# A change to a kernel

A Trainium2 kernel in Tile for eight cores. Each change is traced through the code before it is run; then its result is given, and at the end why.

## The inputs

From the reference program:

~~~python
D_MODEL = 1024
BATCH = 1
SEQ = 2048
DEPTH = 1
N_META = 16
N_HEADS = 16
HEAD_DIM = 64
D_ATTN = N_HEADS * HEAD_DIM
D_CONV = D_MODEL
CONV_K = 31
Q_BLOCK = 128
LN_EPS = 1e-5
DEEPNORM_ALPHA = (2.0 * DEPTH) ** 0.25
DEEPNORM_BETA = (8.0 * DEPTH) ** -0.25
SPLITS = (D_ATTN, D_ATTN, D_ATTN,
          D_ATTN,
          D_CONV, D_CONV,
          D_CONV,
          D_MODEL, D_MODEL)
D_IN = sum(SPLITS)
kernel_name = "stickbreak_conformer_gated_hybrid"
_first_inputs = setup_float32
_narrow_inputs = setup_float32
~~~

The reference program's inputs, by name, type and shape, before any split over the cores:

~~~text
x: bfloat16 [1, 2048, 1024]
meta_tokens: bfloat16 [16, 1024]
emb_ln_g: bfloat16 [1024]
emb_ln_b: bfloat16 [1024]
w_in: bfloat16 [1, 1024, 9216]
dw_w: bfloat16 [1, 31, 1024]
dw_b: bfloat16 [1, 1024]
conv_ln_g: bfloat16 [1, 1024]
conv_ln_b: bfloat16 [1, 1024]
w_attn_out: bfloat16 [1, 1024, 1024]
w_conv_out: bfloat16 [1, 1024, 1024]
w_out: bfloat16 [1, 1024, 1024]
post_ln_g: bfloat16 [1, 1024]
post_ln_b: bfloat16 [1, 1024]
~~~

## The kernel

This version passes the check below.

~~~python
import concourse.bass as bass
from concourse import mybir
AF = mybir.ActivationFunctionType
ALU = mybir.AluOpType
BF = mybir.dt.bfloat16
F32 = mybir.dt.float32
ET = mybir.EngineType
GROUPS = [list(range(8))]
ALPHA = 2.0 ** 0.25
AHI = 1.1875
EPS = 1e-5
SW = 512
def input_shard_spec():
    c8 = ("core_a", "core_b", "hbm")
    return {"dw_w": (None, None, c8), "dw_b": (None, c8)}
def segments(t):
    nb = t + 1
    if t == 15:
        return [(12, 4, False), (8, 4, False), (4, 4, False), (1, 3, False), (0, 1, True)]
    ns = (128 * nb + 16 + 511) // 512
    out, hi = [], nb
    for i in range(ns):
        n = (hi + ns - i - 1) // (ns - i)
        out.append((hi - n, n, i == ns - 1))
        hi -= n
    return out
def kernel(tc, ins, outs):
    nc = tc.nc
    x, out = ins["x"], outs[0]
    w_in = ins["w_in"]
    pid = nc.sync.partition_id()
    with (
        tc.tile_pool(name="const", bufs=1) as cp,
        tc.tile_pool(name="big", bufs=1) as bp,
        tc.tile_pool(name="wk", bufs=2) as wk,
        tc.tile_pool(name="zp", bufs=2, space=bass.MemoryType.PSUM) as zp,
        tc.tile_pool(name="ap", bufs=1, space=bass.MemoryType.PSUM) as app,
        tc.tile_pool(name="fp", bufs=2, space=bass.MemoryType.PSUM) as fp,
        tc.manual_schedule(engines={ET.PE, ET.DVE, ET.Activation, ET.Pool, ET.SP}),
    ):
        xt = wk.tile([128, 2, 1024], BF, name="xt", tag="f4k", bufs=2)
        def load_x(c):
            nc.sync.dma_start(
                out=xt[64 * (c % 2):64 * (c % 2) + 64, c // 2, :],
                in_=x[0, bass.ds(pid * 64 + 512 * c, 64), :])
        load_x(0)
        load_x(1)
        prow = cp.tile([64, 128], BF, name="prow")
        nc.sync.dma_start(out=prow[0:8, :], in_=ins["emb_ln_g"][:].rearrange("(r p) -> r p", p=128))
        nc.sync.dma_start(out=prow[8:16, :], in_=ins["emb_ln_b"][:].rearrange("(r p) -> r p", p=128))
        load_x(2)
        load_x(3)
        mt = wk.tile([16, 1024], BF, name="mt", tag="b2k", bufs=4)
        nc.sync.dma_start(out=mt[:], in_=ins["meta_tokens"][:, :])
        wv = w_in[0].rearrange("(k p) n -> p k n", p=128)
        wp = [bp.tile([128, 8, 128], BF, name="wp%d" % s) for s in range(6)]
        def load_wp(s):
            nc.sync.dma_start(out=wp[s][:], in_=wv[:, :, bass.ds(pid * 128 + 1024 * s, 128)])
        for s in (1, 0, 2):
            load_wp(s)
        ident = cp.tile([128, 128], BF, name="ident")
        nc.gpsimd.memset(ident[:], 0.0)
        nc.gpsimd.affine_select(out=ident[:], in_=ident[:], pattern=[[-1, 128]], compare_op=ALU.not_equal, fill=1.0, base=0, channel_multiplier=1)
        nhalf = cp.tile([128, 1], F32, name="nhalf")
        nc.gpsimd.memset(nhalf[:], -0.5)
        ones_s = [cp.tile([128, 2, SW + 1], F32, name="s%d" % i) for i in range(3)]
        for t in ones_s:
            nc.gpsimd.memset(t[:, :, SW:SW + 1], 1.0)
        selA = cp.tile([128, 2, 128], BF, name="selA")
        mneg = cp.tile([128, 2, 128], BF, name="mneg")
        nc.gpsimd.memset(selA[:], 0.0)
        nc.gpsimd.memset(mneg[:], 0.0)
        for g in range(2):
            for h in range(2):
                v = selA[64 * h:64 * h + 64, g, :]
                nc.gpsimd.affine_select(out=v, in_=v, pattern=[[-1, 128]], compare_op=ALU.not_equal, fill=1.0, base=64 * g, channel_multiplier=1)
        for g in range(2):
            for h in range(2):
                v = mneg[64 * h:64 * h + 64, g, :]
                nc.gpsimd.affine_select(out=v, in_=v, pattern=[[-1, 128]], compare_op=ALU.is_gt, fill=-1.0e9, base=64 * g, channel_multiplier=1)
        i32 = cp.tile([128, 32], BF, name="i32")
        nc.gpsimd.memset(i32[:], 0.0)
        for sh in range(4):
            nc.gpsimd.affine_select(out=i32[:], in_=i32[:], pattern=[[-1, 32]], compare_op=ALU.not_equal, fill=1.0, base=-32 * sh, channel_multiplier=1)
        zer = cp.tile([128, SW + 1], F32, name="zer")
        nc.vector.memset(zer[:], 0.0)
        oinv = cp.tile([128, 128], BF, name="oinv")
        nc.vector.memset(oinv[:], 1.0 / 1024.0)
        ones = cp.tile([128, 128], BF, name="ones")
        nc.vector.memset(ones[:], 1.0)
        wsel = cp.tile([128, 4, 8], BF, name="wsel")
        nc.vector.memset(wsel[:], 0.0)
        vS = bp.tile([128, 17, 128], BF, name="vS")
        nc.vector.memset(vS[:, 16, :], 0.0)
        ihl = cp.tile([128, 2, 128], BF, name="ihl")
        nc.vector.tensor_scalar(ihl[:, 0, :], ident[:], AHI, None, ALU.mult)
        nc.vector.tensor_scalar(ihl[:, 1, :], ident[:], ALPHA - AHI, None, ALU.mult)
        pd = cp.tile([128, 2, 128], F32, name="pd")
        idf = wk.tile([128, 128], F32, name="idf")
        nc.vector.tensor_scalar(idf[:], ident[:], 0.5, None, ALU.mult)
        for e, sgn in ((0, 1.0), (1, -1.0)):
            nc.vector.tensor_scalar(pd[:, e, 0:64], idf[:, 64:128], sgn, None, ALU.mult)
            nc.vector.tensor_scalar(pd[:, e, 64:128], idf[:, 0:64], sgn, None, ALU.mult)
            nc.vector.tensor_tensor(pd[:, e, :], pd[:, e, :], idf[:], ALU.add)
        def veps(var_ap, p):
            ve = wk.tile([128, 1], F32, name="ve", bufs=3)
            nc.vector.tensor_scalar(ve[:p], var_ap, EPS, None, ALU.add)
            return ve
        def rpow(ve, p):
            rs = wk.tile([128, 1], F32, name="rs", bufs=3)
            nc.gpsimd.tensor_tensor(rs[:p], ve[:p], nhalf[:p], ALU.pow)
            return rs
        def rstd(var_ap, p):
            return rpow(veps(var_ap, p), p)
        ptp = fp.tile([128, 16], BF, name="ptp", tag="f")
        nc.tensor.transpose(ptp[:], prow[0:16, :], ident[0:16, 0:16])
        egb = cp.tile([128, 16], F32, name="egb")
        nc.scalar.activation(egb[:], ptp[:], AF.Copy)
        hTl = bp.tile([128, 4, 8, 64], BF, name="hTl")
        hmT = bp.tile([128, 8, 16], BF, name="hmT")
        hg = [bp.tile([128, 8, 512], BF, name="hg%d" % c, tag="k8", bufs=6) for c in range(4)]
        src = [xt[:, 0, :], xt[:, 1, :], mt[:]]
        rows = [128, 128, 16]
        mvs, ves, rss, tps = [None] * 3, [None] * 3, [None] * 3, [None] * 3
        def ln_bn(i):
            p = rows[i]
            st = wk.tile([128, 2, 6], F32, name="st", bufs=3)
            nc.vector.bn_stats(st[:p, 0, :], src[i][:, 0:512])
            nc.vector.bn_stats(st[:p, 1, :], src[i][:, 512:1024])
            mvs[i] = wk.tile([128, 2], F32, name="mv", bufs=3)
            nc.vector.bn_aggr(mvs[i][:p], st[:p])
            ves[i] = veps(mvs[i][:p, 1:2], p)
            rss[i] = rpow(ves[i], p)
        def ln_x(i):
            p = rows[i]
            xn = wk.tile([128, 1024], BF, name="xn", tag="b2k", bufs=4)
            nc.vector.tensor_scalar(xn[:p], src[i], mvs[i][:p, 0:1], rss[i][:p, 0:1], ALU.subtract, ALU.mult)
            ps = tps[i] = zp.tile([128, 2, 4, 256], BF, name="z")
            for k in range(8):
                nc.tensor.transpose(ps[:, k % 2, k // 2, :p], xn[:p, 128 * k:128 * k + 128], ident[:p, :p])
        def ln_out(i):
            p = rows[i]
            for k in range(8):
                v = tps[i][:, k % 2, k // 2, :p]
                if i < 2:
                    v, dst = v.rearrange("p (a i) -> p a i", a=2), hTl[:, 2 * i:2 * i + 2, k, :]
                else:
                    dst = hmT[:, k, :]
                if k % 2 == 0:
                    nc.vector.tensor_scalar(dst, v, egb[:, k:k + 1], egb[:, 8 + k:9 + k], ALU.mult, ALU.add)
                else:
                    nc.scalar.activation(dst, v, AF.Identity, scale=egb[:, k:k + 1], bias=egb[:, 8 + k:9 + k])
        ln_bn(0)
        ln_bn(1)
        ln_x(0)
        ln_out(0)
        ln_x(1)
        ln_bn(2)
        with tc.collective(replica_groups=GROUPS, shared_outs=[t[:] for t in hg], sems=4, stream="hg") as cc:
            incs = []
            for hf in range(2):
                if hf == 1:
                    ln_out(1)
                    ln_x(2)
                    ln_out(2)
                for c in (2 * hf, 2 * hf + 1):
                    incs.append(cc.remote_dma_broadcast_einops(
                        hg[c][:], hTl[:, c, :, :].rearrange("p k i -> p (k i)"),
                        remote_sem=cc.sems[c], repeat="R p f -> S p R f"))
            for c in range(4):
                cc.wait_inc(cc.sems[c], incs[c], acquire=[hg[c][:]])
        for si in (3, 5, 4):
            nc.vector.tensor_copy(wp[si][:, 0, 0:1], hTl[:, 2, 6, 0:1])
            load_wp(si)
        nc.sync.dma_start(out=prow[32:40, :], in_=ins["conv_ln_g"][0].rearrange("(r p) -> r p", p=128))
        nc.sync.dma_start(out=prow[40:48, :], in_=ins["conv_ln_b"][0].rearrange("(r p) -> r p", p=128))
        nc.sync.dma_start(out=prow[48:49, :], in_=ins["dw_b"][:, :])
        for sh in range(4):
            b0 = 1 if sh == 3 else 0
            r0 = 2 - sh + 4 * b0
            for g in range(4):
                nc.sync.dma_start(
                    out=wsel[32 * sh:32 * sh + 32, g, b0:8],
                    in_=ins["dw_w"][0, r0:31:4, 32 * g:32 * g + 32].rearrange("b c -> c b"),
                    allow_slow_non_contiguous=True)
        pgb = []
        for nm in ("post_ln_g", "post_ln_b"):
            t = cp.tile([128, 512], BF, name=nm + "_t")
            for n in range(2):
                nc.sync.dma_start(out=t[64 * n:64 * n + 64, :], in_=ins[nm][0, 512 * n:512 * n + 512].partition_broadcast(64))
            pgb.append(t)
        cgb = cp.tile([128, 17], F32, name="cgb")
        wd = cp.tile([128, 4, 8, 32], BF, name="wd")
        def conv_consts():
            ptc = fp.tile([128, 17], BF, name="ptc", tag="f")
            nc.tensor.transpose(ptc[:], prow[32:49, :], ident[32:49, 32:49])
            nc.scalar.activation(cgb[:], ptc[:], AF.Copy)
            for g in range(4):
                nc.vector.tensor_tensor(
                    wd[:, g], i32[:].unsqueeze(1).to_broadcast([128, 8, 32]),
                    wsel[:, g, :].unsqueeze(2).to_broadcast([128, 8, 32]), ALU.mult)
        wts = {}
        def wload(name, src):
            ts = []
            for i in range(2):
                t = bp.tile([128, 8, 512], BF, name=name, tag="k8", bufs=6)
                nc.sync.dma_start(out=t[:], in_=src[:, :, 512 * i:512 * i + 512])
                ts.append(t)
            wts[name] = lambda k, c0, n: ts[c0 // 512][:, k, c0 % 512:c0 % 512 + n]
        W0 = {"zc": 6144, "ga": 7168, "gc": 8192}
        def load_w0(name):
            wload(name, wv[:, :, W0[name]:W0[name] + 1024])
        def load_sq(name, key):
            wload(name, ins[key][0].rearrange("(k p) n -> p k n", p=128))
        kT = bp.tile([128, 16 + 2048], BF, name="kT")
        qT, szas, uTs, u4s = {}, {}, {}, {}
        def hv(c):
            return hg[c][:].rearrange("p r (k i) -> p r k i", k=8)
        def proj(ps, s, rhs):
            for k in range(8):
                nc.tensor.matmul(ps, lhsT=wp[s][:, k, :], rhs=rhs(k), start=(k == 0), stop=(k == 7))
        rhm = lambda k: hmT[:, k, :]
        def w1_k(c):
            v = hv(c)
            p = fp.tile([128, 512], F32, name="pk", tag="f")
            proj(p[:], 1, lambda k: v[:, :, k, :])
            nc.scalar.activation(kT[:, 16 + 512 * c:528 + 512 * c], p[:], AF.Copy)
            if c == 0:
                p = fp.tile([128, 16], F32, name="pkm", tag="f")
                proj(p[:], 1, rhm)
                nc.scalar.activation(kT[:, 0:16], p[:], AF.Copy)
        def w1_q(c):
            v = hv(c)
            p = fp.tile([128, 512], F32, name="pq", tag="f")
            proj(p[:], 0, lambda k: v[:, :, k, :])
            q = bp.tile([128, 512], BF, name="qT", bufs=3)
            nc.scalar.activation(q[:], p[:], AF.Copy)
            qT[c] = q
        def w1_v(c):
            v = hv(c)
            p = fp.tile([128, 4, 128], F32, name="pv", tag="f")
            for i in range(4):
                for k in range(8):
                    for e in range(2):
                        nc.tensor.matmul(p[64 * e:64 * e + 64, i, :], lhsT=v[:, 2 * i + e, k, :], rhs=wp[2][:, k, :],
                                         start=(k == 0), stop=(k == 7), tile_position=(0, 64 * e), skip_group_check=True)
            nc.scalar.activation(vS[:, 4 * c:4 * c + 4, :], p[:], AF.Copy)
            if c == 0:
                p = fp.tile([16, 128], F32, name="pvm", tag="f")
                for k in range(8):
                    nc.tensor.matmul(p[:], lhsT=hmT[:, k, :], rhs=wp[2][:, k, :], start=(k == 0), stop=(k == 7))
                nc.scalar.activation(vS[0:16, 16, :], p[:], AF.Copy)
        def w1_z(c):
            v = hv(c)
            p = fp.tile([128, 512], F32, name="pz", tag="f")
            proj(p[:], 3, lambda k: v[:, :, k, :])
            sg = wk.tile([128, 512], BF, name="sg", tag="b1k", bufs=6)
            nc.scalar.activation(sg[:], p[:], AF.Sigmoid)
            za = wk.tile([128, 512], BF, name="za", tag="b1k", bufs=6)
            nc.scalar.activation(za[:], p[:], AF.Copy)
            sza = bp.tile([128, 512], BF, name="sza", bufs=4)
            nc.vector.tensor_tensor(sza[:], za[:], sg[:], ALU.mult)
            szas[c] = sza
        def w1_g(c):
            v = hv(c)
            p = fp.tile([128, 512], F32, name="pg", tag="f")
            proj(p[:], 5, lambda k: v[:, :, k, :])
            sg = wk.tile([128, 512], BF, name="sgg", tag="b1k", bufs=6)
            nc.scalar.activation(sg[:], p[:], AF.Sigmoid)
            return sg
        def w1_u(c, sg):
            v = hv(c)
            p = fp.tile([128, 512], F32, name="pu", tag="f")
            proj(p[:], 4, lambda k: v[:, :, k, :])
            ur = wk.tile([128, 512], BF, name="ur", tag="b1k", bufs=6)
            nc.scalar.activation(ur[:], p[:], AF.Copy)
            uT = bp.tile([128, 544], BF, name="uT", bufs=2)
            uTs[c] = uT
            if c == 0:
                pm = fp.tile([128, 2, 16], F32, name="pum", tag="f")
                proj(pm[:, 0, :], 5, rhm)
                proj(pm[:, 1, :], 4, rhm)
                sgm = wk.tile([128, 16], BF, name="sgm")
                nc.scalar.activation(sgm[:], pm[:, 0, :], AF.Sigmoid)
                nc.vector.memset(uT[:, 0:16], 0.0)
                nc.vector.tensor_tensor(uT[:, 16:32], pm[:, 1, :], sgm[:], ALU.mult)
            else:
                nc.vector.tensor_copy(uT[:, 0:32], uTs[c - 1][:, 512:544])
            nc.vector.tensor_tensor(uT[:, 32:544], ur[:], sg[:], ALU.mult)
            u4 = bp.tile([128, 4, 540], BF, name="u4", bufs=2)
            u4s[c] = u4
            for s in range(4):
                for g in range(4):
                    nc.sync.dma_start(out=u4[32 * s:32 * s + 32, g, :], in_=uT[32 * g:32 * g + 32, 4 - s:544 - s])
        later = []
        def a2a(dst, src):
            with tc.collective(replica_groups=GROUPS, shared_outs=[dst], sems=1, stream="a2a") as cc:
                inc = cc.remote_dma_broadcast_einops(dst, src, remote_sem=cc.sems[0], rearrange="R p S f -> S p R f")
                cc.wait_inc(cc.sems[0], inc, acquire=[dst])
        crecv = [bp.tile([128, 2, 8, 64], BF, name="crecv%d" % i) for i in range(2)]
        def conv(c):
            ps = fp.tile([128, 512], F32, name="pc", tag="f")
            for b in range(8):
                for g in range(4):
                    nc.tensor.matmul(ps[32 * g:32 * g + 32, :], lhsT=wd[:, g, b, :], rhs=u4s[c][:, g, 4 * b:4 * b + 512],
                                     start=(b == 0), stop=(b == 7), tile_position=(0, 32 * g))
            cs = wk.tile([128, 8, 64], BF, name="csend", tag="b1k", bufs=6)
            nc.scalar.activation(cs[:].rearrange("p r i -> p (r i)"), ps[:], AF.Identity, bias=cgb[:, 16:17])
            later.append(lambda: a2a(crecv[c // 2][:, c % 2, :, :], cs[:]))
        orecv = [bp.tile([128, 8, 64], BF, name="orecv%d" % c) for c in range(4)]
        cnt = [0]
        chunk_o, chunk_os = {}, {}
        class Unit:
            def __init__(self, t, si, nsegs, b0, nb, meta, prev):
                self.t, self.c, self.si, self.last = t, t // 4, si, si == nsegs - 1
                self.n = 128 * nb + (16 if meta else 0)
                self.k0 = 0 if meta else 16 + 128 * b0
                self.slots = ([(0, 16)] if meta else []) + [((16 if meta else 0) + 128 * i, b0 + i) for i in range(nb)]
                self.prev = prev
                self.ql = slice(128 * (t % 4), 128 * (t % 4) + 128)
            def scores(self):
                n, diag = self.n, self.si == 0
                z = self.z = zp.tile([128, 2, 512], F32, name="z")
                for h in range(2):
                    nc.tensor.matmul(z[:, h, 0:n], lhsT=qT[self.c][64 * h:64 * h + 64, self.ql], rhs=kT[64 * h:64 * h + 64, self.k0:self.k0 + n],
                                     start=True, stop=not diag)
                if diag:
                    for g in range(2):
                        for h in range(2):
                            nc.tensor.matmul(z[:, h, n - 128:n], lhsT=selA[64 * h:64 * h + 64, g, :], rhs=mneg[64 * h:64 * h + 64, g, :],
                                             start=False, stop=(g == 1))
                self.s = ones_s[cnt[0] % 3]
                cnt[0] += 1
                nc.scalar.activation(self.s[:, :, SW - n:SW], z[:, :, 0:n], AF.Sigmoid, scale=-0.125)
            def sticks(self):
                n, lo = self.n, SW - self.n
                e = self.e = bp.tile([128, 2, SW + 1], F32, name="E", bufs=4)
                for h in range(2):
                    src, dst = self.s[:, h, lo:SW + 1], e[:, h, lo:SW + 1]
                    rsrc = bass.AP(src.tensor, src.offset + n, [list(src.ap[0]), [-1, n + 1]])
                    rdst = bass.AP(dst.tensor, dst.offset + n, [list(dst.ap[0]), [-1, n + 1]])
                    init = 1.0 if self.prev is None else self.prev.e[:, h, SW - self.prev.n:SW - self.prev.n + 1]
                    nc.vector.tensor_tensor_scan(rdst, rsrc, zer[:, 0:n + 1], init, ALU.mult, ALU.add)
                a = self.a = wk.tile([128, 2, 512], BF, name="a", bufs=4)
                nc.gpsimd.tensor_tensor(a[:, :, 0:n], e[:, :, lo + 1:SW + 1], e[:, :, lo:SW], ALU.subtract)
            def turn(self):
                ptr = app.tile([128, 4, 2, 128], BF, name="ptr")
                for sl, (off, blk) in enumerate(self.slots):
                    for h in range(2):
                        nc.tensor.transpose(ptr[:, sl, h, :], self.a[:, h, off:off + 128], ident[:])
                m = len(self.slots)
                self.aT = wk.tile([128, 4, 2, 128], BF, name="aT", bufs=3)
                nc.scalar.activation(self.aT[:, 0:m], ptr[:, 0:m], AF.Copy)
            def values(self):
                c, tt = self.c, self.t % 4
                if tt == 0 and self.si == 0:
                    chunk_o[c] = app.tile([128, 4, 128], F32, name="o")
                    chunk_os[c] = wk.tile([128, 8, 64], BF, name="osend", bufs=2)
                o = chunk_o[c][:, tt, :]
                m = len(self.slots)
                for sl, (off, blk) in enumerate(self.slots):
                    for h in range(2):
                        nc.tensor.matmul(o[64 * h:64 * h + 64], lhsT=vS[:, blk, 64 * h:64 * h + 64], rhs=self.aT[:, sl, h, :],
                                         start=(self.si == 0 and sl == 0), stop=(self.last and sl == m - 1),
                                         tile_position=(0, 64 * h), skip_group_check=True)
                if self.last:
                    os = chunk_os[c][:].rearrange("p r i -> p (r i)")
                    nc.vector.tensor_tensor(os[:, self.ql], o, szas[c][:, self.ql], ALU.mult)
                    if tt == 3:
                        later.append(lambda: a2a(orecv[c][:], chunk_os[c][:]))
        units = []
        for t in range(16):
            segs = segments(t)
            prev = None
            for si, (b0, nb, meta) in enumerate(segs):
                prev = Unit(t, si, len(segs), b0, nb, meta, prev)
                units.append(prev)
        gates = {}
        def w0(name):
            w = wts[name]
            g = bp.tile([128, 8, 256], BF, name=name + "g")
            gates[name] = g
            for o2 in range(4):
                ps = fp.tile([128, 2, 256], F32, name="pw0", tag="f")
                for e in range(2):
                    o = 2 * o2 + e
                    for k in range(8):
                        nc.tensor.matmul(ps[:, e, :], lhsT=w(k, 128 * o, 128), rhs=hTl[:, :, k, :],
                                         start=(k == 0), stop=(k == 7))
                dst = g[:, 2 * o2:2 * o2 + 2, :]
                if name == "zc":
                    sg = wk.tile([128, 2, 256], BF, name="sgc", tag="b1k", bufs=6)
                    nc.scalar.activation(sg[:], ps[:], AF.Sigmoid)
                    nc.scalar.activation(dst, ps[:], AF.Copy)
                    nc.vector.tensor_tensor(dst, dst, sg[:], ALU.mult)
                else:
                    nc.scalar.activation(dst, ps[:], AF.Sigmoid)
                yield 2.1
        cz = {}
        def cpath(hf):
            cr = crecv[hf]
            ps = fp.tile([128, 2, 64], F32, name="pmean", tag="f")
            for r in range(8):
                nc.tensor.matmul(ps[:], lhsT=oinv[:], rhs=cr[:, :, r, :], start=(r == 0), stop=(r == 7))
            mean = wk.tile([128, 2, 64], BF, name="mean")
            nc.scalar.activation(mean[:], ps[:], AF.Copy)
            cc = wk.tile([128, 8, 2, 64], BF, name="ccen", tag="b2k", bufs=4)
            for c2 in range(2):
                nc.vector.tensor_tensor(cc[:, :, c2, :], cr[:, c2], mean[:, c2, :].unsqueeze(1).to_broadcast([128, 8, 64]), ALU.subtract)
            sq = wk.tile([128, 8, 128], BF, name="csq", tag="b2k", bufs=4)
            ccf = cc[:].rearrange("p r a b -> p r (a b)")
            nc.vector.tensor_tensor(sq[:], ccf, ccf, ALU.mult)
            yield None
            ps2 = fp.tile([128, 1], F32, name="pvar", tag="f")
            for r in range(8):
                nc.tensor.matmul(ps2[:], lhsT=sq[:, r, :], rhs=oinv[:, 0:1], start=(r == 0), stop=(r == 7))
            rs = rstd(ps2[:], 128)
            yield None
            dg = wk.tile([128, 128], BF, name="dg")
            nc.vector.tensor_scalar(dg[:], ident[:], rs[:, 0:1], None, ALU.mult)
            ps3 = fp.tile([128, 128], F32, name="prs", tag="f")
            nc.tensor.matmul(ps3[:], lhsT=ones[:], rhs=dg[:], start=True, stop=True)
            rsb = wk.tile([128, 128], BF, name="rsb")
            nc.scalar.activation(rsb[:], ps3[:], AF.Copy)
            cb = wk.tile([128, 8, 128], BF, name="cb", tag="b2k", bufs=4)
            nc.vector.tensor_tensor(cb[:], ccf, rsb[:].unsqueeze(1).to_broadcast([128, 8, 128]), ALU.mult)
            for r in range(8):
                nc.vector.tensor_scalar(cb[:, r], cb[:, r], cgb[:, r:r + 1], cgb[:, 8 + r:9 + r], ALU.mult, ALU.add)
            sg = wk.tile([128, 8, 128], BF, name="csg", tag="b2k", bufs=4)
            nc.scalar.activation(sg[:], cb[:], AF.Sigmoid)
            t = bp.tile([128, 8, 128], BF, name="cz%d" % hf)
            nc.vector.tensor_tensor(sg[:], sg[:], cb[:], ALU.mult)
            nc.vector.tensor_tensor(t[:], sg[:], gates["zc"][:, :, 128 * hf:128 * hf + 128], ALU.mult)
            cz[hf] = t
            yield None
        yc = {}
        def yc_mm(hf):
            w = wts["co"]
            t = bp.tile([128, 8, 128], BF, name="yc%d" % hf)
            yc[hf] = t
            for o4 in range(2):
                ps = fp.tile([128, 4, 128], F32, name="pyc", tag="f")
                for e in range(4):
                    o = 4 * o4 + e
                    for k in range(8):
                        nc.tensor.matmul(ps[:, e, :], lhsT=w(k, 128 * o, 128), rhs=cz[hf][:, k, :], start=(k == 0), stop=(k == 7))
                yr = wk.tile([128, 4, 128], BF, name="yr", tag="b1k", bufs=6)
                nc.scalar.activation(yr[:], ps[:], AF.Copy)
                nc.vector.tensor_tensor(t[:, 4 * o4:4 * o4 + 4, :], yr[:], gates["gc"][:, 4 * o4:4 * o4 + 4, 128 * hf:128 * hf + 128], ALU.mult)
                yield 2.1
        def ya_mm(c):
            w = wts["ao"]
            hf, c2 = c // 2, c % 2
            ps = fp.tile([128, 8, 64], F32, name="pya", tag="f")
            for o in range(8):
                for k in range(8):
                    nc.tensor.matmul(ps[:, o, :], lhsT=w(k, 128 * o, 128), rhs=orecv[c][:, k, :], start=(k == 0), stop=(k == 7))
            t = wk.tile([128, 8, 64], BF, name="yat", tag="b1k", bufs=6)
            if c < 3:
                nc.scalar.activation(t[:], ps[:], AF.Copy)
                nc.vector.tensor_tensor(t[:], t[:], gates["ga"][:, :, 64 * c:64 * c + 64], ALU.mult)
            else:
                nc.vector.tensor_tensor(t[:], ps[:], gates["ga"][:, :, 64 * c:64 * c + 64], ALU.mult)
            h2 = wk.tile([128, 8, 64], BF, name="h2", bufs=2)
            nc.vector.tensor_tensor(h2[:], t[:], yc[hf][:, :, 64 * c2:64 * c2 + 64], ALU.add)
            return h2
        def out_mm(c, h2):
            w = wts["o"]
            ps = fp.tile([128, 4, 128], F32, name="pout", tag="f")
            for k in range(4):
                for e in range(2):
                    for n in range(2):
                        nc.tensor.matmul(ps[64 * n:64 * n + 64, k, :], lhsT=hTl[:, c, 4 * n + k, :], rhs=ihl[:, e, :],
                                         start=(k == 0 and e == 0), stop=False, tile_position=(0, 64 * n), skip_group_check=True)
            pf = ps[:].rearrange("p k f -> p (k f)")
            for k in range(8):
                for n in range(2):
                    nc.tensor.matmul(pf[64 * n:64 * n + 64, :], lhsT=h2[:, k, :], rhs=w(k, 512 * n, 512), start=False, stop=(k == 7),
                                     tile_position=(0, 64 * n), skip_group_check=True)
            if c == 3:
                return pf
            r = wk.tile([128, 512], F32, name="rsum", tag="b2k", bufs=4)
            nc.scalar.activation(r[:], pf, AF.Copy)
            return r[:]
        def out_stats(r):
            st = wk.tile([128, 6], F32, name="st1")
            nc.vector.bn_stats(st[:], r)
            mv = wk.tile([128, 2], F32, name="mv1")
            nc.vector.bn_aggr(mv[:], st[:])
            return mv
        def out_rstd(mv):
            pm = fp.tile([128, 3], F32, name="pm", tag="f")
            nc.tensor.matmul(pm[:, 0:2], lhsT=pd[:, 0, :], rhs=mv[:], start=True, stop=True)
            nc.tensor.matmul(pm[:, 2:3], lhsT=pd[:, 1, :], rhs=mv[:, 0:1], start=True, stop=True)
            m3 = wk.tile([128, 3], F32, name="m3")
            nc.vector.tensor_copy(m3[:], pm[:])
            vv = wk.tile([128, 1], F32, name="vv")
            nc.vector.scalar_tensor_tensor(vv[:], m3[:, 2:3], m3[:, 2:3], m3[:, 1:2], ALU.mult, ALU.add)
            return m3, rstd(vv[:], 128)
        ogs = {}
        def out_send(c, r, m3, rs):
            t1 = wk.tile([128, 512], F32, name="lnt", tag="b2k", bufs=4)
            ot = wk.tile([128, 512], BF, name="ot", tag="b1k", bufs=6)
            nc.vector.scalar_tensor_tensor(t1[:], r, m3[:, 0:1], pgb[0][:], ALU.subtract, ALU.mult)
            nc.vector.scalar_tensor_tensor(ot[:], t1[:], rs[:, 0:1], pgb[1][:], ALU.mult, ALU.add)
            def ship():
                if c < 2:
                    ogs[c] = bp.tile([128, 8, 512], BF, name="og", tag="k8", bufs=6)
                og = ogs[c % 2]
                with tc.collective(replica_groups=GROUPS, shared_outs=[og[:]], sems=1, stream="out") as cc:
                    inc = cc.remote_dma_broadcast_einops(og[:], ot[:], remote_sem=cc.sems[0], repeat="R p f -> S p R f")
                    cc.wait_inc(cc.sems[0], inc, acquire=[og[:]])
                for n in range(2):
                    nc.sync.dma_start(
                        out=out[0, 512 * c:512 * c + 512, 512 * n:512 * n + 512].rearrange("(r i) n -> i r n", r=8),
                        in_=og[64 * n:64 * n + 64, :, :])
            later.append(ship)
        h2s = {}
        def ya_step(c):
            h2s[c] = ya_mm(c)
            yield 2.4
        def out_tail(c, r):
            mv = out_stats(r)
            yield None
            m3, rs = out_rstd(mv)
            yield None
            out_send(c, r, m3, rs)
        def out_step(c):
            r = out_mm(c, h2s[c])
            sides.append(out_tail(c, r))
            yield 2.7
        def kqv(c):
            w1_k(c)
            yield 2.1
            w1_q(c)
            yield 2.1
            w1_v(c)
            yield 2.3
        def zug(c):
            w1_z(c)
            yield 2.1
            sg = w1_g(c)
            yield 2.1
            w1_u(c, sg)
            yield 2.2
        def one(f, cost):
            f()
            yield cost
        sides = []
        def fill0():
            yield from zug(0)
            load_w0("zc")
            yield from kqv(1)
        def fill1():
            yield from zug(1)
            yield from one(conv_consts, 0.1)
            load_w0("gc")
            yield from kqv(2)
            yield from one(lambda: conv(0), 2.4)
            yield from zug(2)
        def fill2():
            yield from kqv(3)
            yield from zug(3)
            load_w0("ga")
            yield from one(lambda: conv(1), 2.4)
            yield from w0("zc")
            load_sq("co", "w_conv_out")
            sides.append(cpath(0))
            yield from one(lambda: conv(2), 2.4)
            yield from w0("gc")
            load_sq("ao", "w_attn_out")
            yield from one(lambda: conv(3), 2.4)
        def fill3():
            yield from yc_mm(0)
            for i, v in enumerate(w0("ga")):
                if i == 2:
                    sides.append(cpath(1))
                yield v
            load_sq("o", "w_out")
            yield from ya_step(0)
            yield from ya_step(1)
            yield from yc_mm(1)
            yield from out_step(0)
            yield from out_step(1)
        def flush():
            while later:
                later.pop(0)()
        class Filler:
            def __init__(self, gen):
                self.g, self.debt = gen, 0.0
            def slot(self, cost):
                for side in list(sides):
                    if next(side, "end") == "end":
                        sides.remove(side)
                self.debt += cost
                while self.debt > 0:
                    v = next(self.g, None)
                    if v is None:
                        return
                    self.debt -= v
            def rest(self):
                for _ in self.g:
                    pass
        for _ in kqv(0):
            pass
        costs = [13.2, 22.0, 38.5, 26.0]
        pairs = [units[i:i + 2] for i in range(0, len(units), 2)]
        fills = [fill0, fill1, fill2, fill3]
        filler, cur = Filler(fill0()), 0
        need = [sum(u.n for u in units if u.c == c) for c in range(4)]
        for m in range(len(pairs) + 2):
            new = pairs[m] if m < len(pairs) else []
            mid = pairs[m - 1] if 1 <= m <= len(pairs) else []
            old = pairs[m - 2] if m >= 2 else []
            flush()
            for u in new:
                if u.c != cur:
                    filler.rest()
                    cur = u.c
                    filler = Filler(fills[cur]())
                u.scores()
            for u in old:
                u.values()
            for u in new:
                u.sticks()
            share = sum(costs[u.c] * u.n / need[u.c] for u in new)
            parts = max(1, len(mid))
            for u in mid:
                u.turn()
                filler.slot(share / parts)
            if not mid:
                filler.slot(share)
            if m == len(pairs) - 1:
                filler.rest()
        flush()
        for c in (2, 3):
            h2s[c] = ya_mm(c)
            r = out_mm(c, h2s[c])
            m3, rs = out_rstd(out_stats(r))
            out_send(c, r, m3, rs)
            flush()
        while sides:
            filler.slot(0)
            flush()
~~~

## The check

Each version is built for the chip and then run in the instruction-level simulator with its race detector on. The run must end, and the outputs must be finite and agree with the reference within bounds. A version can fail by a data race, a semaphore race, a deadlock, NaN or inf, wrong values, a read of memory that it has not written, or a refusal by the build. The simulator fills memory that was never written with NaN and refuses most reads of bytes that still belong to an earlier tile. Tile gives a tile its slot at its first write; tiles of one tag take their slots in the order in which the code first writes them, while other ready work may be reordered; a deadlock over slots is found when the kernel is built.

## Change 1, to the kernel above

~~~diff
--- before.py
+++ after.py
@@ -1,5 +1,6 @@
 import concourse.bass as bass
 from concourse import mybir
+from concourse.libnrt import PhysicalAddress, get_dma_mask_from_physical, logical_to_physical_core_id
 AF = mybir.ActivationFunctionType
 ALU = mybir.AluOpType
 BF = mybir.dt.bfloat16
@@ -130,48 +131,51 @@
             mvs[i] = wk.tile([128, 2], F32, name="mv", bufs=3)
             nc.vector.bn_aggr(mvs[i][:p], st[:p])
             ves[i] = veps(mvs[i][:p, 1:2], p)
-            rss[i] = rpow(ves[i], p)
         def ln_x(i):
             p = rows[i]
             xn = wk.tile([128, 1024], BF, name="xn", tag="b2k", bufs=4)
             nc.vector.tensor_scalar(xn[:p], src[i], mvs[i][:p, 0:1], rss[i][:p, 0:1], ALU.subtract, ALU.mult)
             ps = tps[i] = zp.tile([128, 2, 4, 256], BF, name="z")
-            for k in range(8):
+            for k in (0, 2, 4, 6, 1, 3, 5, 7):
                 nc.tensor.transpose(ps[:, k % 2, k // 2, :p], xn[:p, 128 * k:128 * k + 128], ident[:p, :p])
         def ln_out(i):
             p = rows[i]
             for k in range(8):
                 v = tps[i][:, k % 2, k // 2, :p]
-                if i < 2:
-                    v, dst = v.rearrange("p (a i) -> p a i", a=2), hTl[:, 2 * i:2 * i + 2, k, :]
-                else:
-                    dst = hmT[:, k, :]
-                if k % 2 == 0:
-                    nc.vector.tensor_scalar(dst, v, egb[:, k:k + 1], egb[:, 8 + k:9 + k], ALU.mult, ALU.add)
-                else:
-                    nc.scalar.activation(dst, v, AF.Identity, scale=egb[:, k:k + 1], bias=egb[:, 8 + k:9 + k])
+                pieces = [(v[:, 64 * a:64 * a + 64], hTl[:, 2 * i + a, k, :]) for a in range(2)] if i < 2 else [(v, hmT[:, k, :])]
+                for v, dst in pieces:
+                    if k % 2 == 0:
+                        nc.vector.tensor_scalar(dst, v, egb[:, k:k + 1], egb[:, 8 + k:9 + k], ALU.mult, ALU.add)
+                    else:
+                        nc.scalar.activation(dst, v, AF.Identity, scale=egb[:, k:k + 1], bias=egb[:, 8 + k:9 + k])
+        def wp_after(si, c):
+            nc.vector.tensor_copy(wp[si][:, 0, 0:1], hTl[:, c, 6, 0:1])
+            load_wp(si)
         ln_bn(0)
+        rss[0] = rpow(ves[0], 128)
         ln_bn(1)
+        rss[1] = rpow(ves[1], 128)
         ln_x(0)
         ln_out(0)
         ln_x(1)
-        ln_bn(2)
         with tc.collective(replica_groups=GROUPS, shared_outs=[t[:] for t in hg], sems=4, stream="hg") as cc:
             incs = []
             for hf in range(2):
                 if hf == 1:
                     ln_out(1)
-                    ln_x(2)
-                    ln_out(2)
+                    wp_after(3, 2)
+                    ln_bn(2)
                 for c in (2 * hf, 2 * hf + 1):
                     incs.append(cc.remote_dma_broadcast_einops(
                         hg[c][:], hTl[:, c, :, :].rearrange("p k i -> p (k i)"),
                         remote_sem=cc.sems[c], repeat="R p f -> S p R f"))
             for c in range(4):
                 cc.wait_inc(cc.sems[c], incs[c], acquire=[hg[c][:]])
-        for si in (3, 5, 4):
-            nc.vector.tensor_copy(wp[si][:, 0, 0:1], hTl[:, 2, 6, 0:1])
-            load_wp(si)
+        rss[2] = rpow(ves[2], 16)
+        ln_x(2)
+        ln_out(2)
+        wp_after(5, 3)
+        wp_after(4, 3)
         nc.sync.dma_start(out=prow[32:40, :], in_=ins["conv_ln_g"][0].rearrange("(r p) -> r p", p=128))
         nc.sync.dma_start(out=prow[40:48, :], in_=ins["conv_ln_b"][0].rearrange("(r p) -> r p", p=128))
         nc.sync.dma_start(out=prow[48:49, :], in_=ins["dw_b"][:, :])
@@ -363,11 +367,15 @@
                         nc.tensor.matmul(o[64 * h:64 * h + 64], lhsT=vS[:, blk, 64 * h:64 * h + 64], rhs=self.aT[:, sl, h, :],
                                          start=(self.si == 0 and sl == 0), stop=(self.last and sl == m - 1),
                                          tile_position=(0, 64 * h), skip_group_check=True)
-                if self.last:
+                if self.last and tt == 3:
                     os = chunk_os[c][:].rearrange("p r i -> p (r i)")
-                    nc.vector.tensor_tensor(os[:, self.ql], o, szas[c][:, self.ql], ALU.mult)
-                    if tt == 3:
-                        later.append(lambda: a2a(orecv[c][:], chunk_os[c][:]))
+                    of = chunk_o[c][:].rearrange("p a q -> p (a q)")
+                    if c < 3:
+                        ob = wk.tile([128, 512], BF, name="ob", tag="b1k", bufs=6)
+                        nc.scalar.activation(ob[:], of, AF.Copy)
+                        of = ob[:]
+                    nc.vector.tensor_tensor(os, of, szas[c][:], ALU.mult)
+                    later.append(lambda: a2a(orecv[c][:], chunk_os[c][:]))
         units = []
         for t in range(16):
             segs = segments(t)
@@ -404,6 +412,7 @@
                 nc.tensor.matmul(ps[:], lhsT=oinv[:], rhs=cr[:, :, r, :], start=(r == 0), stop=(r == 7))
             mean = wk.tile([128, 2, 64], BF, name="mean")
             nc.scalar.activation(mean[:], ps[:], AF.Copy)
+            yield None
             cc = wk.tile([128, 8, 2, 64], BF, name="ccen", tag="b2k", bufs=4)
             for c2 in range(2):
                 nc.vector.tensor_tensor(cc[:, :, c2, :], cr[:, c2], mean[:, c2, :].unsqueeze(1).to_broadcast([128, 8, 64]), ALU.subtract)
@@ -411,21 +420,28 @@
             ccf = cc[:].rearrange("p r a b -> p r (a b)")
             nc.vector.tensor_tensor(sq[:], ccf, ccf, ALU.mult)
             yield None
+            yield None
             ps2 = fp.tile([128, 1], F32, name="pvar", tag="f")
             for r in range(8):
                 nc.tensor.matmul(ps2[:], lhsT=sq[:, r, :], rhs=oinv[:, 0:1], start=(r == 0), stop=(r == 7))
-            rs = rstd(ps2[:], 128)
+            ve = wk.tile([128, 1], F32, name="cve")
+            nc.scalar.activation(ve[:], ps2[:], AF.Copy, bias=EPS)
+            rs = rpow(ve, 128)
             yield None
             dg = wk.tile([128, 128], BF, name="dg")
             nc.vector.tensor_scalar(dg[:], ident[:], rs[:, 0:1], None, ALU.mult)
+            yield None
+            yield None
             ps3 = fp.tile([128, 128], F32, name="prs", tag="f")
             nc.tensor.matmul(ps3[:], lhsT=ones[:], rhs=dg[:], start=True, stop=True)
             rsb = wk.tile([128, 128], BF, name="rsb")
             nc.scalar.activation(rsb[:], ps3[:], AF.Copy)
+            yield None
             cb = wk.tile([128, 8, 128], BF, name="cb", tag="b2k", bufs=4)
             nc.vector.tensor_tensor(cb[:], ccf, rsb[:].unsqueeze(1).to_broadcast([128, 8, 128]), ALU.mult)
             for r in range(8):
                 nc.vector.tensor_scalar(cb[:, r], cb[:, r], cgb[:, r:r + 1], cgb[:, 8 + r:9 + r], ALU.mult, ALU.add)
+            yield None
             sg = wk.tile([128, 8, 128], BF, name="csg", tag="b2k", bufs=4)
             nc.scalar.activation(sg[:], cb[:], AF.Sigmoid)
             t = bp.tile([128, 8, 128], BF, name="cz%d" % hf)
@@ -508,8 +524,16 @@
                     ogs[c] = bp.tile([128, 8, 512], BF, name="og", tag="k8", bufs=6)
                 og = ogs[c % 2]
                 with tc.collective(replica_groups=GROUPS, shared_outs=[og[:]], sems=1, stream="out") as cc:
-                    inc = cc.remote_dma_broadcast_einops(og[:], ot[:], remote_sem=cc.sems[0], repeat="R p f -> S p R f")
-                    cc.wait_inc(cc.sems[0], inc, acquire=[og[:]])
+                    for arm in tc.SwitchCoreId([ET.Pool]):
+                        rank = arm.logical % 8
+                        node4 = int(arm) // 128
+                        phys = [logical_to_physical_core_id(arm.logical - rank + r, node4, trn_type="TRN2") for r in range(8)]
+                        masks = [get_dma_mask_from_physical(p, phys[0]) for p in phys]
+                        pa = PhysicalAddress.from_phys(phys[0])
+                        cc.remote_dma(og[:, rank, :], ot[:], remote_sem=cc.sems[0], pid=pa.pnc, routing_id=pa.rid,
+                                      dma_engine_mask=masks[rank])
+                        if rank == 0:
+                            cc.wait_inc(cc.sems[0], sum(bin(m).count("1") for m in masks), acquire=[og[:]])
                 for n in range(2):
                     nc.sync.dma_start(
                         out=out[0, 512 * c:512 * c + 512, 512 * n:512 * n + 512].rearrange("(r i) n -> i r n", r=8),
@@ -559,29 +583,36 @@
             yield from one(lambda: conv(0), 2.4)
             yield from zug(2)
         def fill2():
+            yield from one(lambda: conv(1), 2.4)
             yield from kqv(3)
+            sides.append(cpath(0))
+            yield from w0("zc")
+            load_w0("ga")
             yield from zug(3)
-            load_w0("ga")
-            yield from one(lambda: conv(1), 2.4)
-            yield from w0("zc")
             load_sq("co", "w_conv_out")
-            sides.append(cpath(0))
             yield from one(lambda: conv(2), 2.4)
             yield from w0("gc")
             load_sq("ao", "w_attn_out")
             yield from one(lambda: conv(3), 2.4)
         def fill3():
-            yield from yc_mm(0)
             for i, v in enumerate(w0("ga")):
-                if i == 2:
+                if i == 1:
                     sides.append(cpath(1))
                 yield v
             load_sq("o", "w_out")
+            while 0 not in cz:
+                yield None
+            yield from yc_mm(0)
             yield from ya_step(0)
             yield from ya_step(1)
+            yield from out_step(0)
+            while 1 not in cz:
+                yield None
             yield from yc_mm(1)
-            yield from out_step(0)
             yield from out_step(1)
+        def fill4():
+            yield from ya_step(2)
+            yield from out_step(2)
         def flush():
             while later:
                 later.pop(0)()
@@ -589,9 +620,7 @@
             def __init__(self, gen):
                 self.g, self.debt = gen, 0.0
             def slot(self, cost):
-                for side in list(sides):
-                    if next(side, "end") == "end":
-                        sides.remove(side)
+                self.step()
                 self.debt += cost
                 while self.debt > 0:
                     v = next(self.g, None)
@@ -599,11 +628,16 @@
                         return
                     self.debt -= v
             def rest(self):
-                for _ in self.g:
-                    pass
+                for v in self.g:
+                    if v is None:
+                        self.step()
+            def step(self):
+                for side in list(sides):
+                    if next(side, "end") == "end":
+                        sides.remove(side)
         for _ in kqv(0):
             pass
-        costs = [13.2, 22.0, 38.5, 26.0]
+        costs = [12.5, 20.5, 37.0, 26.0]
         pairs = [units[i:i + 2] for i in range(0, len(units), 2)]
         fills = [fill0, fill1, fill2, fill3]
         filler, cur = Filler(fill0()), 0
@@ -623,7 +657,7 @@
                 u.values()
             for u in new:
                 u.sticks()
-            share = sum(costs[u.c] * u.n / need[u.c] for u in new)
+            share = sum(costs[u.c] * u.n / need[u.c] for u in new) if new else 5.0
             parts = max(1, len(mid))
             for u in mid:
                 u.turn()
@@ -632,13 +666,12 @@
                 filler.slot(share)
             if m == len(pairs) - 1:
                 filler.rest()
+                filler = Filler(fill4())
         flush()
-        for c in (2, 3):
-            h2s[c] = ya_mm(c)
-            r = out_mm(c, h2s[c])
-            m3, rs = out_rstd(out_stats(r))
-            out_send(c, r, m3, rs)
-            flush()
+        h2s[3] = ya_mm(3)
+        r3 = out_mm(3, h2s[3])
+        m3, rs = out_rstd(out_stats(r3))
         while sides:
             filler.slot(0)
-            flush()
+        out_send(3, r3, m3, rs)
+        flush()
~~~

### Trace

1. The diff in order.
 - An import of physical-core helpers.
 - The layer-norm prologue: `rpow` leaves `ln_bn`, transpose order changes, `ln_out` writes per 64 columns, `ln_x(2)` and `ln_out(2)` move behind the hg collective, and `wp_after` replaces the loop over `(3, 5, 4)`.
 - `values`: one evacuation per chunk, with a new `ob` (tag b1k).
 - `cpath`: more `yield None`, and a ScalarE `cve` instead of `rstd(ps2)`.
 - `ship`: a per-core `remote_dma` to core 0 of the group.
 - `fill2`/`fill3` reordered, `fill4` new, `Filler.step` split out, `costs` changed.
 - The tail: chunk 2 goes through `fill4`, chunk 3 stays explicit.

2. Prologue. Are `rss`, `tps` and `hmT` written before use? `rss[0]` and `rss[1]` are set after their `ln_bn`; `rss[2] = rpow(ves[2], 16)` precedes `ln_x(2)`. Tag b2k holds mt, xn0, xn1, xn2: four tiles in four slots. The third "z" tile reuses that of `tps[0]`, whose readers in `ln_out(0)` come earlier. `wp_after(3, 2)` reads `hTl[:, 2, 6]` after `ln_out(1)`; `wp_after(5, 3)` reads c=3, also written there. `hmT` is first read in `kqv(0)`, after `ln_out(2)`. Every reader has its writer in front.

3. `values`. Does a later `start` in the same bank destroy finished quarters? `o` is [128, 4, 128] F32, 2 KiB, one bank. Units run in order of t, so tt=0 has its last matmul before tt=1 sets `start`. The Trainium skill (PSUM) says `first_mm` clears bits, not data, so the finished 512-byte quarters stay readable. `szas[c][:]` is [128, 512], matching `of`. The next chunk's `o` follows the evacuation in program order.

4. `cve`. A ScalarE Copy from PSUM with an immediate bias into SBUF F32; Pool then reads SBUF only. Operands are legal for both engines.

5. Tag k8, six slots. `load_w0("ga")` now precedes `zug(3)`, which reads hg3. Is there a cycle? When ga is loaded, hg2 has had its last reader (`zug(2)` in fill1) and `w0("zc")` has read both zc tiles. Even if ga1 took hg3's slot, the wait would sit on the SP queue for `zug(3)`'s matmuls, and those need no later SP transfer. No cycle follows from these lines.

6. Tag b1k, six slots. After `conv(1)`'s cs come four sgc tiles, then sg; za would be the first to need the slot back. Work of more than 15 cost units lies between, hence several `flush()` calls. Closed by the `flush()` at the head of each pair.

7. Sides against `flush()`. `conv(c)` only queues its exchange: `later.append(lambda: a2a(crecv[c // 2][:, c % 2, :, :], cs[:]))`. The transfer is issued at the next `flush()`, once per pair. A side steps at every `slot`, so twice per pair. Can `cpath` be traced before its `crecv` is written?

 For hf=0: units per chunk come from `segments`: 1+1+1+2=5, then 2+2+2+3=9, then 3+3+3+4=13, then 4+4+4+5=17. Chunk 2 starts at unit 14, pair 7. Its need is 1168+1296+1424+1552=5440, so a slot is about 2.4 to 3.4. `conv(1)` is first in fill2, traced in pair 7's first slot; `kqv(3)` takes 6.5 more, so `sides.append(cpath(0))` comes in a later pair, behind pair 8's `flush()`. hf=0 closes.

8. The same for hf=1, `if i == 1: sides.append(cpath(1))`. It needs the exchanges of `conv(2)` and `conv(3)`. Costs in fill2 before `conv(3)`: 2.4 + 6.5 (kqv) + 8.4 (zc) + 6.4 (zug) + 2.4 (conv 2) + 8.4 (gc) = 34.5.

 Budget: chunk 2 has units 14 to 26. Unit 26 is t=11's last segment: nb=12 in four parts of 3 blocks, so n=384+16=400. It falls in pair 13 with unit 27 (t=12, first segment, n=512). Budget through pair 12 is 37·(5440−400)/5440 = 34.28. That is below 34.5, so after the last gc yield the debt is −0.22 and `conv(3)` has not been traced.

9. Pair 13. `flush()` runs first. Scores of unit 26 follow, then unit 27 has `u.c != cur`, so `filler.rest()` runs: it loads ao and traces `conv(3)`, whose a2a enters `later`. No `flush()` follows inside this pair. Then `filler = Filler(fill3())`.

 Share: 37·400/5440 + 26·512/7488 = 2.72 + 1.78 = 4.498, where need[3] = 1680+1808+1936+2064 = 7488. `mid` is pair 12, two units, so each slot gets 2.249.
 - Slot 1: `w0("ga")` i=0 yields 2.1, debt 0.149 > 0, so the generator resumes. At i=1 it appends `cpath(1)` and yields 2.1, debt −1.951.
 - Slot 2: `self.step()` runs first and advances `cpath(1)` to its first yield. It traces `nc.tensor.matmul(ps[:], lhsT=oinv[:], rhs=cr[:, :, r, :], ...)` with cr = `crecv[1]`, both c2 halves, r = 0..7.

10. Who has written `crecv[1][:, 1]` by then? Only `a2a(crecv[1][:, 1, :, :], cs)` from `conv(3)`, issued by `flush()` at m=14, later in program order. `crecv1` is its own name in a bufs=1 pool, so the half has no other writer. Could the dependency tracker order the read behind that write? The schedule is manual and the read comes first in the code, so the later write must wait on the read instead. The `conv(2)` half, traced from cost 23.7, was flushed pairs earlier. The mean matmul therefore takes 64 never-written columns per r, on every core.

11. Was the old placement different? There `yc_mm(0)` (4.2) and two ga items preceded the append at i == 2, pushing it past pair 14's `flush()`. The new `while 1 not in cz` guard orders the consumer of `cz`, not `cpath`'s read of `crecv`.

12. Remaining places. og0 needs a k8 slot while co, ao and o fill six. By the budgets `yc_mm(1)` begins in pair 18 if `cz[1]` is ready, with ship(0) flushed at pair 20; this timing depends on `cpath(1)` and comes later than step 9. In `ship`, rank 0 alone waits, for the summed mask bits, while the other cores' DMA source and og store rest on builder handling not printed.

13. Weighing: steps 8 to 10 follow from constants at build time and hold on every schedule; the doubts of step 12 are only possible and come later. The expected failure is the PE read of the unwritten half of `crecv[1]`. Its bytes hold the NaN fill, so NaN would be the other face of the same fault.

Verdict before the run: it reads memory that it has not written, or goes out of bounds (chance of passing: 6 in 100).

### Result

The version read memory that it had not written, or went out of bounds.

~~~text
concourse.bass_interp.WorkerFailure: Worker process crashed during simulation: 1 (exit code 1), 2 (exit code 1), 4 (exit code 1), 5 (exit code 1), 6 (exit code 1), 7 (exit code 1)
Worker 1 raised RuntimeError: Attempt to read data for sbuf tensor crecv1_368 (id: 59) accessed memory that's partially uninitialized
(The other workers' errors are in this exception's `raised`, and on stderr.)
~~~

## Trying a fix

Steps 8 to 10 found it. The message's `crecv1_368`, partially uninitialized on worker 1, is `crecv[1]`, whose `conv(3)` half still sits in `later` when `cpath(1)` takes its first step. The repair puts that step behind pair 14's `flush()`; the append at `i == 1` alone comes too early.

~~~diff
--- before.py
+++ after.py
@@ -597,5 +597,5 @@
         def fill3():
             for i, v in enumerate(w0("ga")):
-                if i == 1:
+                if i == 2:
                     sides.append(cpath(1))
                 yield v
~~~

Pair 13's second slot has already stepped the sides when its debt of 0.298 reaches `i == 2`, so `cpath(1)` first steps behind pair 14's `flush()`. Its ninth step, in pair 18, sets `cz[1]`; `yc_mm(1)` is then traced in pairs 18 and 19, before pair 20's `ship(0)` asks for a k8 slot. The main risk left is the new `ship`, which fills og only on rank 0 and was possibly hidden by this fault. Chance of passing: 77 in 100.

The patched version read memory that it had not written, or went out of bounds.

~~~text
concourse.bass_interp.WorkerFailure: Worker process crashed during simulation: 4 (exit code 1), 5 (exit code 1), 8 (exit code 1)
Worker 4 raised RuntimeError: Attempt to read data for sbuf tensor og_2923 (id: 284) accessed memory that's potentially conflicting with
- co_1769 (line 210, id: 184)
(The other workers' errors are in this exception's `raised`, and on stderr.)
~~~

### A second try, on top of the first

The first fault is gone: `crecv1` is no longer named, and another that it hid now shows. Worker 4's message says that a read of `og_2923` meets bytes of `co_1769`, an earlier tag k8 tile. In `ship`, every arm of `SwitchCoreId` aims `remote_dma` at `phys[0]`, so only rank 0's og receives data, and only rank 0 announces a count. Yet the two stores to `out` stand after the join and read og on every core. On the other seven, og was never written and its slot still holds w_conv_out. The lines that send to `phys[0]` alone set it off. A repair must fill og wherever it is stored. The two broadcast lines return there; all else of change 1 stays.

~~~diff
--- before.py
+++ after.py
@@ -525,14 +525,6 @@
                 og = ogs[c % 2]
                 with tc.collective(replica_groups=GROUPS, shared_outs=[og[:]], sems=1, stream="out") as cc:
-                    for arm in tc.SwitchCoreId([ET.Pool]):
-                        rank = arm.logical % 8
-                        node4 = int(arm) // 128
-                        phys = [logical_to_physical_core_id(arm.logical - rank + r, node4, trn_type="TRN2") for r in range(8)]
-                        masks = [get_dma_mask_from_physical(p, phys[0]) for p in phys]
-                        pa = PhysicalAddress.from_phys(phys[0])
-                        cc.remote_dma(og[:, rank, :], ot[:], remote_sem=cc.sems[0], pid=pa.pnc, routing_id=pa.rid,
-                                      dma_engine_mask=masks[rank])
-                        if rank == 0:
-                            cc.wait_inc(cc.sems[0], sum(bin(m).count("1") for m in masks), acquire=[og[:]])
+                    inc = cc.remote_dma_broadcast_einops(og[:], ot[:], remote_sem=cc.sems[0], repeat="R p f -> S p R f")
+                    cc.wait_inc(cc.sems[0], inc, acquire=[og[:]])
                 for n in range(2):
                     nc.sync.dma_start(
~~~

Each sender now writes its slice into og on all eight cores, and each core's stores wait for the 16 increments that the eight senders add. That is the form of the passing kernel, so slot and semaphore handling are known. `ship(0)` and `ship(1)` still come after the last reader of co, which leaves two k8 slots. The remaining risk is in the new tail order, where `ship(2)` and `ship(3)` share the last flush, and looks small. Chance of passing: 88 in 100.

The patched version passed the check.

The pass shows that with `i == 2` and the broadcast restored no fault is left that the check finds; the patched version was not run on a chip. Both faults are cured, not quieted. Given up is the send to rank 0 alone, one part of change 1. `i == 2` still rests on the debts; a guard in `cpath` on the flushed exchange would not.

## Why change 1 failed

The deciding rule of the first fault: `wait_inc` with `acquire=[dst]` holds this core's reads and writes of `dst` that come later in the code, and this read came earlier. Before the change 38.5·5040/5440 = 35.67 had `conv(3)` traced in pair 12 and flushed at the head of pair 13, and `cpath(1)` was appended only in pair 15. By the code a chip would be harmed too: the mean of the last 64 columns would come from leftover bytes.

The rule of the second: a push fills the buffer only on the cores that it names, and a declared count neither moves data nor fills a buffer. Unless it is confined to some cores, a read after the arms runs on every core, so it needs the data on every core. The old broadcast gave it that. On a chip seven cores would store leftover weights.

The trace in hindsight. Steps 8 to 10 decided the first run; their numbers recount correctly. Step 6 is false: "za would be the first to need the slot back"; `ob` of chunk 1, traced at m=8, sits between `conv(1)`'s cs and the sgc tiles, so sg is first. Step 7's "about 2.4 to 3.4" is 2.61 to 3.48 for pairs 7 to 12. Step 11 omits that the `costs` cut mattered: at 38.5 `conv(3)` was already flushed by pair 13. Step 12's doubt over `ship` proved right in the second run; step 13 had ranked it as "only possible", though the printed arms and stores already settle it. Step 12's "rank 0 alone waits" is false: the declaration holds no engine, and the stores after the join wait in every arm for the largest count announced, which the join pads the other arms up to. Its doubt over k8 slots did not come true in the patched version, which passed.

To carry over. When a change retunes a cost budget or moves work between generators that trace code, recount by pair whether the queued exchange is flushed before its reader is traced; `acquire=` holds later reads and writes, never an earlier read. When a broadcast becomes a send to one core, look for every reader that still runs on all cores.
